# A change to a kernel

A Trainium2 kernel in raw Bass. Each change is traced through the code before it is run; then its result is given, and at the end why.

## The inputs

From the reference program:

~~~python
D_MODEL = 1024
BATCH = 1
SEQ = 128
DEPTH = 1
DEC_BATCH = 1
DEC_SEQ = 512
PAST_LEN = 256
GRID_W = 64
HEAD_DIM = 64
GROUP_W = D_MODEL // 4
D_MIX = 4 * GROUP_W
H_A = GROUP_W // HEAD_DIM
DK_A = HEAD_DIM
DV_A = HEAD_DIM
W_A = H_A * HEAD_DIM
H_B = GROUP_W // HEAD_DIM
DK_B = HEAD_DIM
DV_B = HEAD_DIM
W_B = H_B * HEAD_DIM
H_C = GROUP_W // HEAD_DIM
DK_C = HEAD_DIM
DV_C = HEAD_DIM
W_C = H_C * HEAD_DIM
W_D = GROUP_W
GDN_CONV = 5
HYENA_CONV = 3
HYENA_ORDER = 2
CHUNK = 64
HGRN_CHUNK = 16
POS_BANDS = 16
POS_DIM = 1 + 2 * POS_BANDS
FILTER_HIDDEN = 64
HYENA_TARGET = 1e-2
HYENA_FAST_DECAY = 0.3
HYENA_SLOW_DECAY = 1.5
N_EXPERTS = 64
TOP_K = 8
D_EXPERT = 128
D_SHARED = 128
ROUTED_SCALE = 2.5
EPS = 1e-6
IN_SIZES = (W_A, W_A, W_A, W_A, 2 * H_A, 2 * H_A,
            W_B, W_B, W_B, 2 * W_B,
            W_C, W_C, W_C, W_C, 2 * H_C, 2 * H_C,
            3 * W_D)
N_IN = 4 * W_A + 4 * H_A + 5 * W_B + 4 * W_C + 4 * H_C + 3 * W_D
~~~

The reference program's inputs, by name, type and shape:

~~~text
x_prompt: float32 [1, 128, 1024]
x_sample: float32 [1, 512, 1024]
c: float32 [1, 1024]
state_gdn: float32 [1, 1, 2, 4, 64, 64]
state_hgrn: float32 [1, 1, 2, 4, 64, 64]
state_mlstm_c: float32 [1, 1, 2, 4, 64, 64]
state_mlstm_n: float32 [1, 1, 2, 4, 64]
state_mlstm_m: float32 [1, 1, 2, 4]
c_ctx: float32 [1024]
norm1_g: float32 [1, 1024]
norm2_g: float32 [1, 1024]
w_mod: float32 [1, 1024, 6144]
b_mod: float32 [1, 6144]
w_in: float32 [1, 1024, 4128]
gdn_conv: float32 [1, 5, 768]
gdn_a_log: float32 [1, 2, 4]
gdn_dt_bias: float32 [1, 2, 4]
gdn_norm_g: float32 [1, 64]
hgrn_lb_logits: float32 [1, 2, 256]
hgrn_norm_g: float32 [1, 64]
mlstm_f_bias: float32 [1, 2, 4]
mlstm_norm_g: float32 [1, 64]
hyena_conv: float32 [1, 3, 768]
filt_w1: float32 [1, 33, 64]
filt_b1: float32 [1, 64]
filt_w2: float32 [1, 64, 64]
filt_b2: float32 [1, 64]
filt_w3: float32 [1, 64, 1024]
filt_freq: float32 [1, 64]
hyena_d: float32 [1, 2, 256]
w_out: float32 [1, 1024, 1024]
router_w: float32 [1, 1024, 64]
router_bias: float32 [1, 64]
exp_w_gate: float32 [1, 64, 1024, 128]
exp_w_up: float32 [1, 64, 1024, 128]
exp_w_down: float32 [1, 64, 128, 1024]
sh_w_gate: float32 [1, 1024, 128]
sh_w_up: float32 [1, 1024, 128]
sh_w_down: float32 [1, 128, 1024]
final_g: float32 [1024]
~~~

## The kernel

This version passes the check below. Parts that the changes do not touch are left out, as marked.

~~~python
import concourse.bass as bass
from concourse import mybir
from contextlib import ExitStack
import numpy as np
P = 128
D = 1024
KT = D // P
NT = 5
TOK = NT * P
SMP = 512
GW = 64
NE = 64
TOPK = 8
HD = 64
MW = 256
# ... lines 16 to 23 left out
def shape_constants():
# ... lines 25 to 38 left out
    after = np.stack([row > col, row < col], 1)
# ... lines 40 to 55 left out
    fwd5 = f5.reshape(4, P, 2 * SMP).transpose(1, 0, 2).reshape(P, -1)
    inv5 = i5.reshape(8, P, SMP).transpose(1, 0, 2).reshape(P, -1)
    inv1 = i1.reshape(2, P, P).transpose(1, 0, 2).reshape(P, -1)
    dfts = np.concatenate([fwd5, inv5, f1, inv1], 1).astype(np.float32)
    def positions(length):
# ... lines 61 to 65 left out
        feats = np.concatenate([tn[:, None], np.cos(ang), -np.sin(ang)], 1)
# ... lines 67 to 72 left out
    feats = np.ascontiguousarray(np.concatenate([fa, fb], 0).T).astype(np.float32)
    decay = np.concatenate([da, db], 0).reshape(NT, P, 2 * MW).transpose(1, 0, 2)
    decay = np.ascontiguousarray(decay).reshape(P, -1).astype(np.float32)
# ... lines 76 to 79 left out
def trunk_program(nc, T):
# ... lines 81 to 90 left out
    with ctx:
# ... lines 92 to 94 left out
        def sem(name):
            stage_sems.append(nc.alloc_semaphore(name=name))
            return stage_sems[-1]
        class Steps:
            def __init__(self, eng, name):
                self.eng, self.n = eng, 0
                self.sem = sem(name)
            def done(self, ins):
                self.n += 1
                ins.then_inc(self.sem, 1)
                self.eng.wait_ge(self.sem, self.n)
        PS = ctx.enter_context(nc.psum_tensor("PS", [P, 8, 512], F))
# ... lines 107 to 111 left out
        ident, ones, blk = at["ident"], at["ones"], at["blk"]
# ... lines 113 to 115 left out
        after = at["after"].rearrange("p (d n) -> p d n", d=2)
        ARENA = 53200 - sum(CONST_W.values())
        arena = sb("arena", ARENA)
# ... lines 119 to 124 left out
        def part(start, words):
            return arena[:, start:start + words]
        x_at, y_at, r1_at, r2_at, r3_at = region(5120), region(5120), region(15360), region(19300), region(1500)
        par_at = region(ARENA - top[0])
        par_end = [par_at]
        def small(words):
            a = par_end[0]
            par_end[0] += words
            assert par_end[0] <= ARENA, par_end[0] - ARENA
            return part(a, words)
# ... lines 135 to 147 left out
        consts_in, x_in, x_back = sem("consts_in"), sem("x_in"), sem("x_back")
        cond_in, params_in, cond_silu = sem("cond_in"), sem("params_in"), sem("cond_silu")
        mod_in = [sem("mod_in0"), sem("mod_in1")]
        mod_ready, mod_taken, scl_ready = sem("mod_ready"), sem("mod_taken"), sem("scl_ready")
        sq1_done, root1, xn_done, xT_ready = sem("sq1_done"), sem("root1"), sem("xn_done"), sem("xT_ready")
        mod2_in, mod2_ready, mod2_mul = [sem("mod2_in0"), sem("mod2_in1")], sem("mod2_ready"), sem("mod2_mul")
        mean1, hT_smp, hT_pro, hTp_done = sem("mean1"), sem("hT_smp"), sem("hT_pro"), sem("hTp_done")
# ... lines 155 to 186 left out
        w_in_sem = [sem(f"w_in{i}") for i in range(3)]
        small_in, proj_ready, proj_taken, pads_zero = sem("small_in"), sem("proj_ready"), sem("proj_taken"), sem("pads_zero")
        gdn_conv_read = sem("gdn_conv_read")
        ones_col, dve_beg = sem("ones_col"), sem("dve_beg")
        cbuf = part(x_at, 6 * CONV_W).rearrange("p (k n) -> p k n", k=6)
        sq = part(r1_at + 5120, 4 * TOK)
# ... lines 193 to 196 left out
        rows_in, rows_T, rows_zero, taps_ready = sem("rows_in"), sem("rows_T"), sem("rows_zero"), sem("taps_ready")
        rows = part(r2_at + 16700, 768)
        tapsT = small(60).rearrange("p (k r) -> p k r", k=6)
        prm_raw, prm = small(24), small(24)
        lb_row = part(x_at, 512)
        lbn = small(8)
        l2_rec, silu_done, sq_done, l2_sum, l2_eps, l2_root, k_unit = (sem(n) for n in
            ("l2_rec", "silu_done", "sq_done", "l2_sum", "l2_eps", "l2_root", "k_unit"))
        hy_conv, hy_out, tr_ready, tr_taken, prm_in = (sem(n) for n in
            ("hy_conv", "hy_out", "tr_ready", "tr_taken", "prm_in"))
        softin, softabs, softexp, softlog, scal_ready, scal_ps = (sem(n) for n in
            ("softin", "softabs", "softexp", "softlog", "scal_ready", "scal_ps"))
        spi = small(NT * 16).rearrange("p (t g h) -> p t g h", t=NT, g=4)
        spa = small(NT * 16).rearrange("p (t g h) -> p t g h", t=NT, g=4)
        beta = small(NT * 8).rearrange("p (t d h) -> p t d h", t=NT, d=2)
        gl = small(NT * 16).rearrange("p (d t w h) -> p d t w h", d=2, t=NT, w=2)
        cs = small(NT * 16).rearrange("p (d t w h) -> p d t w h", d=2, t=NT, w=2)
        tot = small(NT * 16).rearrange("p (d t w h) -> p d t w h", d=2, t=NT, w=2)
        egc = small(NT * 8).rearrange("p (d t h) -> p d t h", d=2, t=NT)
        beg = small(NT * 8).rearrange("p (d t h) -> p d t h", d=2, t=NT)
        cc = small(NT * 8).rearrange("p (d t h) -> p d t h", d=2, t=NT)
        nalog = small(8)
        scal_done, egc_done, alog_exp, beta_done, fo_done = (sem(n) for n in
            ("scal_done", "egc_done", "alog_exp", "beta_done", "fo_done"))
        lb_in, lb_e, lb_work = sem("lb_in"), sem("lb_e"), sem("lb_work")
        lbt = [part(r3_at, 512), part(r3_at + 512, 512)]
        UNITS = [(0, 4, 1), (1, 4, 1)] + [(d, n if d == 0 else 3 - n, 0) for n in range(4) for d in range(2)]
        seen = set()
        FIRST = []
        for _, t, _ in UNITS:
# ... lines 227 to 230 left out
        pool_area = {"u1": (r1_at + 8960, 6400), "u2": (x_at, 5120), "u3": (r3_at, 1500), "s": (r2_at, 3876)}
# ... lines 232 to 242 left out
        states_zero, states_in = sem("states_zero"), sem("states_in")
# ... lines 244 to 251 left out
        gel = small(4)
        (g_tn, g_lvT, g_diag, g_row, g_egb, g_x, g_dt, g_kq, g_mt, g_at, g_ms, g_lv1, g_p, g_lv2, g_t, g_bk, g_uw, g_wt, g_wTr,
         g_wT, g_ws, g_vn, g_qd, g_eld, g_el, g_kd, g_o, g_st, g_otaken, g_staken) = (sem("g_" + n) for n in (
# ... lines 255 to 263 left out
        mst = small(16).rearrange("p (s d h) -> p s d h", s=2, d=2)
        m_raw = small(8)
        mmx, mmu, mden = small(4), small(4), small(4)
        mex = small(12).rearrange("p (k h) -> p k h", k=3)
        (m_in, m_zero, m_dc, m_cb, m_qk, m_dmu, m_mb, m_x, m_eqx, m_sm, m_wd, m_eq, m_ex, m_wt, m_qd, m_kw, m_o, m_st,
         m_otaken, m_staken) = (sem("m_" + n) for n in
# ... lines 270 to 276 left out
        (h_lt, h_kt, h_x, h_xa, h_kT, h_e, h_ek, h_kTs, h_qe, h_ke, h_kd, h_lvl, h_merge, h_o, h_st, h_otaken,
         h_staken) = (sem("h_" + n) for n in "lt kt x xa kT e ek kTs qe ke kd lvl merge o st otaken staken".split())
        norm_row = small(3 * HD).rearrange("p (m n) -> p m n", m=3)
        ho_ss = small(3 * 20)
        (n_in, n_sq, n_ss, n_root, n_on, n_tr, n_taken) = (sem("n_" + x) for x in "in sq ss root on tr taken".split())
        MIX = [0, 1, 2]
        sq_at = x_at + 3840
# ... lines 284 to 289 stand in the diff
            def _(sp):
                sp.dma_start(cond[:, 0, :], T["c"].rearrange("a (p k) -> p (a k)", k=KT)).then_inc(cond_in, 16)
                sp.dma_start(cond[:, 1, :], T["c_ctx"].rearrange("(p k) -> p k", k=KT)).then_inc(cond_in, 16)
# ... lines 293 to 306 left out
                for i, n in enumerate(("gdn_dt_bias", "gdn_a_log", "mlstm_f_bias")):
# ... lines 308 to 319 left out
                for n, g in enumerate(slotted):
# ... lines 321 to 331 left out
                for name, S, w in (("state_gdn", gS, HD), ("state_hgrn", hS, HD), ("state_mlstm_c", mS, 65)):
                    for d in range(2):
                        for h in range(4):
# ... lines 335 to 337 left out
                            if w == 65:
                                sp.dma_start(S[HD * par:HD * par + HD, 0, d, pt, w * par + HD:w * par + HD + 1],
                                             T["state_mlstm_n"][0, 0, d, h].rearrange("(n a) -> n a", a=1),
                                             allow_slow_non_contiguous=True).then_inc(states_in, 16)
                for m, n in enumerate(("gdn_norm_g", "hgrn_norm_g", "mlstm_norm_g")):
                    sp.dma_start(norm_row[:, m, :], T[n].to_broadcast([P, HD])).then_inc(n_in, 16)
                y_tail = T["y_rows"].rearrange("(b p) d -> p b d", p=P)[:, TOK * TOPK // P:, :]
                sp.dma_start(y_tail, spread(at["strict"][:, 0:D], 1, NE)).then_inc(tail_out, 16)
                sp.wait_ge(g_staken, 2)
                sp.wait_ge(m_staken, 2)
                sp.wait_ge(h_staken, 2)
                for name, S, w in (("new_gdn", gS, HD), ("new_hgrn", hS, HD), ("new_c", mS, 65)):
                    for d in range(2):
                        for h in range(4):
# ... lines 352 to 354 left out
                            if w == 65:
                                sp.dma_start(T["new_n"][0, 0, d, h].rearrange("(n a) -> n a", a=1),
                                             S[HD * par:HD * par + HD, 1, d, pt, w * par + HD:w * par + HD + 1],
                                             allow_slow_non_contiguous=True).then_inc(s_out, 16)
                                sp.dma_start(T["new_m"][0, 0, d:d + 1, h:h + 1],
# ... lines 360 to 365 stand in the diff
                    pe.wait_ge(mod_in[j], 16)
                    for m in range(KT):
                        for k in range(KT):
# ... lines 369 to 388 left out
                def decay_sums():
# ... lines 390 to 393 left out
                    pe.matmul(PS[:, 6, 128:208], ones, gl.rearrange("p d t w h -> p (d t w h)"),
# ... lines 395 to 403 left out
                for n, (g, i) in enumerate(OUTPUTS):
                    name, extra, kind = GROUPS[g]
                    b0, b1 = 2 * (n % 3), 2 * (n % 3) + 1
                    if i == 0:
                        if kind == "s":
                            pe.wait_ge(small_in, 32)
                        else:
                            s = slotted.index(g)
# ... lines 412 to 420 left out
                    if kind == "f":
                        for k in range(KT):
                            pe.matmul(PS[:, b0, :], w[:, k, i * P:(i + 1) * P], hT[:, k, 0:SMP], start=(k == 0), stop=(k == KT - 1))
                        for k in range(KT):
                            mm = pe.matmul(PS[:, b1, 0:P], w[:, k, i * P:(i + 1) * P], hT[:, k, SMP:TOK],
# ... lines 426 to 435 left out
                    if n in SUM_AFTER:
                        j = SUM_AFTER.index(n)
# ... lines 438 to 440 left out
                        for m in range(KT):
                            for c in range(2):
                                a = 16 * j + 2 * m + c
                                mm = pe.matmul(PS[:, 6, a:a + 1], mod_acc[c][:, m:D:KT], ones[:, 0:1], start=True, stop=True)
# ... lines 445 to 471 left out
                def gdn_head(u):
# ... lines 473 to 478 left out
                    else:
                        pe.wait_ge(m_otaken, u)
                        pe.wait_ge(m_staken, u)
                    pe.matmul(PS[:, 0, :], ones, gDG.rearrange("p h n -> p (h n)"), start=True, stop=True).then_inc(g_row, 1)
# ... lines 483 to 489 left out
                def mlstm_rows(u, n):
                    d, t, s = UNITS[u]
                    c = slice(t * P, (t + 1) * P)
                    if n == 0:
# ... lines 494 to 496 left out
                        pe.matmul(PS[:, 0, :], ones, mDC.rearrange("p h n -> p (h n)"), start=True, stop=True).then_inc(m_cb, 1)
# ... lines 498 to 504 left out
                    elif n == 2:
                        pe.wait_ge(m_dmu, u + 1)
                        pe.matmul(PS[:, 1, :], ones, mDC.rearrange("p h n -> p (h n)"), start=True, stop=True).then_inc(m_mb, 1)
# ... lines 508 to 587 left out
                def hgrn_exponents(u, q):
                    d = UNITS[u][0]
                    if q == 0:
                        pe.wait_ge(h_lt, u + 1)
                        if u == 0:
                            pe.wait_ge(m_otaken, len(UNITS))
                            pe.wait_ge(m_staken, len(UNITS))
                            pe.wait_ge(g_staken, len(UNITS))
# ... lines 596 to 602 left out
                def hgrn_keys(u):
                    if u > 0:
                        pe.wait_ge(h_merge, (LV + 1) * (u - 1) + LV)
                    pe.matmul(PS[:, 5, 0:256], after[:, UNITS[u][0], :], hlt, start=True, stop=True).then_inc(h_xa, 1)
# ... lines 607 to 661 left out
            def _(dve):
# ... lines 663 to 793 left out
                dve.tensor_tensor(qk_flat[:, 2 * TOK:], qk_flat[:, 2 * TOK:], rq[:, 2 * TOK:], ALU.mult).then_inc(k_unit, 1)
# ... lines 795 to 829 left out
                def mlstm_step(u, n):
# ... lines 831 to 861 left out
                    elif n == 5:
# ... lines 863 to 873 left out
                        if FIRST[u]:
                            dve.tensor_tensor(out, num[:, :, 0:HD], spread(mden, 2, HD), ALU.mult).then_inc(m_otaken, 1)
                        else:
                            dve.tensor_tensor(heads(mtmp), num[:, :, 0:HD], spread(mden, 2, HD), ALU.mult).then_inc(m_otaken, 1)
                            dve.wait_ge(m_otaken, u + 1)
                            dve.tensor_tensor(out, out, heads(mtmp), ALU.add)
                    elif n == 6:
# ... lines 881 to 887 left out
                        i.then_inc(m_staken, 1)
                        dve.wait_ge(m_staken, u + 1)
# ... lines 890 to 944 left out
                for u, (d, t, s) in enumerate(UNITS):
                    end = last_token(d)
                    A4 = hAT.rearrange("p (par pt) n -> p par pt n", par=2)
                    for r in range(LV + 1):
# ... lines 949 to 953 left out
                        else:
                            dve.wait_ge(h_merge, (LV + 1) * u + r)
                            mask = strict[:, d, r - 1, :].bitcast(U32)
                            dve.copy_predicated(A4, spread(spread(mask, 1, 2), 1, 2), src).then_inc(h_merge, 1)
# ... lines 958 to 972 left out
                for i, m in enumerate(MIX):
# ... lines 974 to 976 left out
                    dve.wait_ge((g_otaken, h_otaken, m_otaken)[m], len(UNITS))
# ... lines 978 to 986 left out
                    for pt in range(2):
# ... lines 988 to 996 left out
                        dve.tensor_tensor(y[:, SMP:TOK], y[:, SMP:TOK], PS[:, b + 1, 0:P], ALU.mult).then_inc(n_taken, 1)
            @block.scalar
            def _(act):
# ... lines 1000 to 1017 left out
                def leave(dst_s, dst_p, b0, func, scale=1.0):
                    act.activation(dst_s, PS[:, b0, :], func, scale=scale)
                    act.activation(dst_p, PS[:, b0 + 1, 0:P], func, scale=scale).then_inc(proj_taken, 1)
                PRO = slice(SMP + 2, SMP + 2 + P)
                def silu_qkv():
                    act.wait_ge(gdn_conv_read, 1)
                    act.activation(qkT[:, :, 0:SMP], cbuf[:, 0:4, 0:SMP], ACT.Silu).then_inc(silu_done, 1)
                    act.activation(qkT[:, :, SMP:TOK], cbuf[:, 0:4, PRO], ACT.Silu).then_inc(silu_done, 1)
                    act.activation(vT[:, :, 0:SMP], cbuf[:, 4:6, 0:SMP], ACT.Silu).then_inc(silu_done, 1)
                    act.activation(vT[:, :, SMP:TOK], cbuf[:, 4:6, PRO], ACT.Silu).then_inc(silu_done, 1)
# ... lines 1028 to 1035 left out
                for n, (g, i) in enumerate(OUTPUTS):
# ... lines 1037 to 1055 left out
                    elif name == "qb":
                        act.activation(hqT[:, i, 0:SMP].rearrange("p (w r) -> p w r", r=SMP // GW),
                                       PS[:, b0, :].rearrange("p (r w) -> p w r", w=GW), ACT.Copy)
                        act.activation(hqT[:, i, SMP:TOK], PS[:, b0 + 1, 0:P], ACT.Copy).then_inc(proj_taken, 1)
# ... lines 1060 to 1062 left out
                    elif name == "ib":
                        act.activation(hv[:, i, :], PS[:, b0, 0:MW], ACT.Copy).then_inc(proj_taken, 1)
                    elif name == "fb":
                        act.activation(fgate[:, i, extra:extra + MW], PS[:, b0, 0:MW], ACT.Sigmoid).then_inc(proj_taken, 1)
                    elif name == "vc":
                        act.activation(mv[:, i, :, 0:HD], PS[:, b0, 0:MW].rearrange("p (h n) -> p h n", h=4),
                                       ACT.Copy).then_inc(proj_taken, 1)
                    else:
                        act.activation(smt[:, i].rearrange("p g (par pt) -> p g par pt", par=2),
                                       PS[:, b0, 0:32].rearrange("p (g pt par) -> p g par pt", pt=2, par=2),
                                       ACT.Copy).then_inc(proj_taken, 1)
                act.wait_ge(l2_rec, 5)
                act.activation(rq, rq, ACT.Sqrt).then_inc(l2_root, 1)
                def take_tokens(n):
                    dst = kv_tok[:, n, :] if n < NT else mh_tok[:, n - NT, :]
                    act.wait_ge(tr_ready, n + 1)
                    act.activation(dst, PS[:, 5 + n % 3, :], ACT.Copy).then_inc(tr_taken, 1)
# ... lines 1080 to 1083 left out
                act.activation(hy[:, :, SMP:TOK], cbuf[:, 0:4, PRO], ACT.Copy).then_inc(hy_out, 1)
                act.activation(yT[:, 6:8, 0:SMP], cbuf[:, 4:6, 0:SMP], ACT.Copy)
                act.activation(yT[:, 6:8, SMP:TOK], cbuf[:, 4:6, PRO], ACT.Copy).then_inc(hy_out, 1)
                def gdn_exps(u):
                    act.wait_ge(g_x, u + 1)
                    act.activation(gDT, gX, ACT.Exp, scale=-1.0).then_inc(g_dt, 1)
# ... lines 1090 to 1096 left out
                for u in range(len(UNITS)):
# ... lines 1098 to 1102 left out
                    act.activation(mWD, mX, ACT.Exp, scale=-1.0).then_inc(m_wd, 1)
                    act.wait_ge(m_eqx, u + 1)
                    act.activation(mDC, mDC, ACT.Exp, scale=-1.0).then_inc(m_eq, 1)
# ... lines 1106 to 1108 left out
                    act.activation(gwt.rearrange("p pt (par n) -> p pt par n", par=2), uw[:, :, :, HD:P], ACT.Copy,
                                   scale=-1.0).then_inc(g_wt, 1)
                    act.wait_ge(g_wTr, u + 1)
                    act.activation(gwT.rearrange("p pt n -> p (pt n)"), PS[:, 6, 0:256], ACT.Copy).then_inc(g_wT, 1)
                    if u + 1 < len(UNITS):
                        gdn_exps(u + 1)
                for u, (d, t, s) in enumerate(UNITS):
                    if u == 0:
                        act.wait_ge(fo_done, 1)
                        act.wait_ge(g_staken, len(UNITS))
                        act.wait_ge(m_staken, len(UNITS))
# ... lines 1120 to 1130 left out
                    act.activation(hkT, PS[:, 4, 0:256], ACT.Copy).then_inc(h_kTs, 1)
# ... lines 1132 to 1134 left out
                for i, m in enumerate(MIX):
# ... lines 1136 to 1139 left out
            def _(pool):
# ... lines 1141 to 1154 left out
                pool.memset(part(r2_at, 3088), 0.0).then_inc(states_zero, 1)
# ... lines 1156 to 1168 left out
                for u, (d, t, s) in enumerate(UNITS):
# ... lines 1170 to 1197 left out
                for u, (d, t, s) in enumerate(UNITS):
                    if u == 0:
                        pool.wait_ge(fo_done, 1)
                        pool.wait_ge(g_staken, len(UNITS))
                        pool.wait_ge(m_staken, len(UNITS))
# ... lines 1203 to 1212 left out
                    pool.wait_ge(h_kt, u + 1)
                    pool.tensor_tensor(hkd, hkd, hkt, ALU.mult).then_inc(h_kd, 1)
        nc.all_engine_barrier()
# ... lines 1216 to 1231 stand in the diff
        hdif = part(r1_at + 11520, NT * 512).rearrange("p (t o n) -> p t o n", t=NT, o=2)
        hsq = [part(x_at + 2560 + 1024 * i, 1024).rearrange("p (o s n) -> p o s n", o=2, s=2) for i in range(2)]
        rn = part(x_at, 1024).rearrange("p (s n) -> p s n", s=2)
# ... lines 1235 to 1238 left out
        z1 = part(dec_at, 2 * TOK).rearrange("p (k n) -> p k n", k=2)
        ctmp = part(dec_at + 1300, TOK)
        z1_tok = part(r1_at + 14080, NT * MW).rearrange("p (t n) -> p t n", t=NT)
        pr = [part(x_at + 3584, 1024).rearrange("p (k n) -> p k n", k=4), part(r3_at, 1024).rearrange("p (k n) -> p k n", k=4)]
        FT = [(0, f) for f in range(4)] + [(1, 0)]
        (f_in, f_dft, f_1, f_z, f_s, f_h, f_hf, f_sq, f_nrm, f_ne, f_nr, f_rn, f_sd, f_H, f_Ht, f_HC, c_Z, c_pr, c_Y, c_y,
         c_out, c_z1, c_tr, c_trt, f_row) = (sem("f_" + n) for n in
# ... lines 1246 to 1248 left out
        gate_row = part(r2_at, 4096).rearrange("p (g c n) -> p g c n", g=2, c=2)
        gdiag = [part(r2_at + 4096 + 1024 * i, 1024).rearrange("p (k n) -> p k n", k=8) for i in range(2)]
        acc = part(r2_at + 6144, 5120).rearrange("p (t n) -> p t n", t=NT)
        otmp = [part(r1_at + 13312 + 512 * i, 512) for i in range(2)]
        h2T = part(y_at, 5120).rearrange("p (k n) -> p k n", k=KT)
        rw = part(r3_at, 512).rearrange("p (k n) -> p k n", k=KT)
        rb = part(r3_at + 512, NE)
        score = part(r3_at + 576, NT * NE).rearrange("p (t n) -> p t n", t=NT)
        gate = part(r3_at + 896, NT * NE).rearrange("p (t n) -> p t n", t=NT)
        biased = small(NE)
        top8, gsum = small(8), small(8)
        fin_row = part(r1_at + 14336, 1024)
        scl2 = small(16).rearrange("p (k c) -> p k c", c=2)
        (o_w, o_x, o_rw, o_rb, o_fg, o_scl, o_gd, o_gr, o_gt, o_ps, o_mul, o_x1, n2_sq, n2_mean, n2_root, n2_xn, n2_tr, n2_s,
         n2_p, r_ps, r_sig, r_g, b_ps, b_cp) = (sem("o_" + n) for n in
         "w x rw rb fg scl gd gr gt ps mul x1 sq mean root xn tr s p rps rsig rg bps bcp".split())
        mask = part(r1_at, NT * NE).rearrange("p (t n) -> p t n", t=NT)
        h2 = xn
        U = 4
        BLOCKS = TOK * TOPK // P + NE
# ... lines 1269 to 1272 left out
        ew = [part(a, 3072) for a in (r2_at + 11264, r2_at + 14336, r1_at + 8192, r1_at + 11264)]
# ... lines 1274 to 1276 left out
        sact, sup, shid = (part(a, TOK) for a in (r2_at + 4096, r2_at + 4736, r2_at + 5376))
        keep = [r2_at + 17408]
        def kept(words):
            keep[0] += words
            assert keep[0] <= r2_at + 19300
            return part(keep[0] - words, words)
        index = kept(P + NT)
# ... lines 1284 to 1287 left out
        D1 = kept(NT * NE).rearrange("p (t n) -> p t n", t=NT)
        d8 = kept(PAIRS).rearrange("p (t k) -> p t k", t=NT)
        g8 = kept(PAIRS).rearrange("p (t k) -> p t k", t=NT)
        pick = kept(TOPK * NE).rearrange("p (k n) -> p k n", k=TOPK)
        taken = [r1_at + NT * NE]
# ... lines 1293 to 1296 left out
        off = scratch((NT + 1) * NE).rearrange("p (t n) -> p t n", t=NT + 1)
        cum = [scratch(2 * NE) for _ in range(2)]
        cmpb, ecol, ngf, erow = scratch(NE), scratch(1), scratch(1), scratch(P)
        dest, hi, lo = scratch(PAIRS), scratch(PAIRS), scratch(PAIRS)
        at_slot = [scratch(TOPK * P).rearrange("p (k n) -> p k n", k=TOPK) for _ in range(2)]
        at_block = [scratch(TOPK * (BLOCKS + 1)).rearrange("p (k n) -> p k n", k=TOPK) for _ in range(2)]
# ... lines 1303 to 1305 left out
        gact = part(r2_at + 4096, P)
        hid = [part(r2_at + 4224 + P * i, P) for i in range(2)]
        GB = 8
        back = [part(r1_at + 1024 * i, 1024) for i in range(GB)]
        fmul = part(r2_at + 11264, 1024)
        fjunk = part(r2_at + 12288, 1024)
        m_idx, m_cnt, m_off, m_hi, m_at, m_bl, m_tab, m_ecol, m_erow, m_exp, m_tok, m_dest, m_beq = (
            sem("m_" + n) for n in "idx cnt off hi at bl tab ecol erow exp tok dest beq".split())
        s_w, s_gu, s_up, s_act, s_hid, s_ps, s_acc = (sem("s_" + n) for n in "w gu up act hid ps acc".split())
        h2_out, x_col = sem("h2_out"), sem("x_col")
        e_w, e_x = [sem(f"e_w{j}") for j in range(U)], [sem(f"e_x{j}") for j in range(U)]
        e_tr, e_xT, e_gu, e_silu, e_hid, e_ps, e_y = (sem("e_" + n) for n in "tr xT gu silu hid ps y".split())
        e_out = [sem("e_out0"), sem("e_out1")]
        g_in, g_used = [sem(f"g_in{j}") for j in range(GB)], sem("g_used")
        y_all = sem("y_all")
        f_x2, f_sq2, f_mn, f_rt, f_y, y_out = (sem("f2_" + n) for n in "x2 sq mn rt y out".split())
        def group_count(eng):
            eng.wait_ge(m_exp, 1)
            return eng.value_load(block_expert[0:1, P:P + 1], min_val=0, max_val=GROUPS - LEAST) + LEAST
# ... lines 1325 to 1336 stand in the diff
                sp.wait_ge(c_trt, NT)
                sp.dma_start(w_out[:, :, :], T["w_out"].rearrange("a (k p) n -> p (a k) n", p=P)).then_inc(o_w, 16)
                sp.dma_start(xt[:, 0:4, :], T["x_sample"].rearrange("a (t p) d -> p (a t) d", p=P)).then_inc(o_x, 16)
                sp.dma_start(xt[:, 4, :], T["x_prompt"].rearrange("a p d -> p (a d)")).then_inc(o_x, 16)
                sp.dma_start(rw[:, :, :], T["router_w"].rearrange("a (p k) n -> p (a k) n", k=KT)).then_inc(o_rw, 16)
                sp.dma_start(rb, T["router_bias"].to_broadcast([P, NE])).then_inc(o_rb, 16)
# ... lines 1343 to 1350 left out
                sp.dma_start(index, T["index"]).then_inc(m_idx, 16)
                for t in range(NT):
                    sp.wait_ge(b_cp, 2 * t + 2)
                    sp.dma_start(T["h2_rows"][t * P:(t + 1) * P, :], h2[:, t, :]).then_inc(h2_out, 16)
                def load_block(b, j):
                    e = sp.value_load(block_expert[0:1, bass.ds(b, 1)], min_val=0, max_val=NE - 1)
# ... lines 1357 to 1366 left out
                sp.wait_ge(h2_out, 16 * NT)
# ... lines 1368 to 1377 left out
                    sp.wait_ge(f_y, t + 1)
                    dst = T["y_sample"].rearrange("a (t p) d -> p (a t) d", p=P)[:, t] if t < 4 else T["y_prompt"][0]
                    sp.dma_start(dst, acc[:, t, :]).then_inc(y_out, 16)
# ... lines 1381 to 1387 stand in the diff
                    pe.matmul(PS[0:HD, b, :], w, src[:, 0:SMP], start=True, stop=True)
                    pe.matmul(PS[0:HD, b + 1, 0:P], w, src[:, SMP:TOK], start=True, stop=True).then_inc(f_1, 1)
                pe.wait_ge(f_s, 2)
                for t in range(NT):
                    if t >= 2:
                        pe.wait_ge(f_hf, t - 1)
                    for o in range(2):
                        mm = pe.matmul(PS[:, 4 + 2 * (t % 2) + o, :], hid2[:, t * P:(t + 1) * P], fw3[:, 512 * o:512 * o + 512],
                                       start=True, stop=True)
                    mm.then_inc(f_h, 1)
                for t in range(NT):
                    pe.wait_ge(f_sq, t + 1)
                    for side in range(2):
                        mm = pe.matmul(PS[:, t // 4, :], ones, hsq[t % 2][:, :, side, :],
# ... lines 1402 to 1405 left out
                for i, (s, f) in enumerate(FT):
                    m, t0, nt = (fwd1, 4, 1) if s else (fwd5, 0, 4)
# ... lines 1408 to 1418 left out
                for o in range(2):
# ... lines 1420 to 1428 left out
                    for i, (s, f) in enumerate(FT):
                        m, t0, nt = (fwd1, 4, 1) if s else (fwd5, 0, 4)
# ... lines 1431 to 1444 left out
                    for pt in range(2):
                        for k in range(8):
                            mm = pe.matmul(PS[:, 4 + pt, :], spec[:, k, P * pt:P * pt + P], inv5[:, k, :], start=k == 0, stop=k == 7)
                    mm.then_inc(c_y, 1)
                    for pt in range(2):
                        for k in range(2):
                            mm = pe.matmul(PS[:, 6, P * pt:P * pt + P], spec[:, 8 + k, P * pt:P * pt + P], inv1[:, k, :],
                                           start=k == 0, stop=k == 1)
                    mm.then_inc(c_y, 1)
                for n, (g, c) in enumerate([(g, c) for g in range(2) for c in range(2)]):
# ... lines 1455 to 1457 left out
                    for half in range(2):
                        mm = pe.matmul(PS[:, 2 * (n % 2) + half, :], ones,
# ... lines 1460 to 1485 left out
                for t in range(NT):
                    if t == 4:
                        pe.wait_ge(r_sig, 1)
                    for k in range(KT):
                        mm = pe.matmul(PS[:, 4 + t % 4, 0:NE], h2T[:, k, t * P:(t + 1) * P], rw[:, k, :], start=k == 0, stop=k == KT - 1)
                    mm.then_inc(r_ps, 1)
                for n in range(2 * NT):
                    t, half = n // 2, n % 2
                    if n >= 4:
                        pe.wait_ge(b_cp, n - 3)
# ... lines 1496 to 1501 stand in the diff
                    for half in range(2):
                        for k in range(KT):
# ... lines 1504 to 1514 stand in the diff
                        pe.wait_ge(s_hid, 1)
                    if n >= 2:
                        pe.wait_ge(s_acc, n - 1)
# ... lines 1518 to 1522 left out
                for t in range(NT):
                    pe.wait_ge(m_at, t + 1)
                    pe.wait_ge(m_bl, t + 1)
                    for k in range(TOPK):
                        mm = pe.matmul(PS[:, 6, 0:BLOCKS + 1], at_slot[t % 2][:, k, :], at_block[t % 2][:, k, :],
# ... lines 1528 to 1550 left out
                pe.wait_ge(m_tok, 1)
# ... lines 1552 to 1565 left out
            def _(dve):
# ... lines 1567 to 1571 left out
                for i in range(2):
                    b = 2 * i
                    dve.wait_ge(f_1, i + 1)
                    dve.tensor_scalar(fz[:, 0:SMP], PS[0:HD, b, :], fcol[:, 2 * i:2 * i + 1], fcol[:, 1:2], ALU.add, ALU.mult)
                    dve_order.done(dve.tensor_scalar(fz[:, SMP:TOK], PS[0:HD, b + 1, 0:P], fcol[:, 2 * i:2 * i + 1], fcol[:, 1:2],
                                                     ALU.add, ALU.mult))
                    dve_order.done(dve.tensor_scalar(fn, fz, 1.0 / TWO_PI, MAGIC, ALU.mult, ALU.add))
                    dve_order.done(dve.tensor_scalar(fn, fn, MAGIC, None, ALU.subtract))
                    dve_order.done(dve.scalar_tensor_tensor(out=fz, in0=fn, scalar=-HI, in1=fz, op0=ALU.mult, op1=ALU.add))
# ... lines 1581 to 1586 stand in the diff
                        i = dve.tensor_tensor(hf[:, t, o].rearrange("p s n -> p (s n)"), PS[:, 4 + 2 * (t % 2) + o, :],
                                              decay[:, t, :], ALU.mult)
                    i.then_inc(f_hf, 1)
# ... lines 1590 to 1597 left out
                for i, (s, f) in enumerate(FT):
# ... lines 1599 to 1608 left out
                for o in range(2):
                    for i, (s, f) in enumerate(FT):
# ... lines 1611 to 1621 left out
                    for s in range(2):
                        dve.wait_ge(c_y, 2 * o + s + 1)
                        for pt in range(2):
                            cols = slice(0, SMP) if s == 0 else slice(SMP, TOK)
# ... lines 1626 to 1644 left out
                for n, (g, c) in enumerate(GR):
# ... lines 1646 to 1673 left out
                dve.wait_ge(r_sig, NT)
                dve.wait_ge(o_rb, 16)
                for t in range(NT):
# ... lines 1677 to 1683 left out
                    dve.tensor_scalar(gate[:, t, :], gate[:, t, :], gsum[:, 0:1], 2.5, ALU.mult, ALU.mult).then_inc(r_g, 1)
                    dve.wait_ge(r_g, t + 1)
                dve.wait_ge(m_idx, 16)
# ... lines 1687 to 1689 left out
                dve.wait_ge(m_cnt, 1)
                for t in range(NT):
                    dve.tensor_tensor(off[:, t + 1, :], off[:, t, :], PS[:, 7, t * NE:(t + 1) * NE], ALU.add).then_inc(m_off, 1)
# ... lines 1693 to 1730 left out
                for t in range(NT):
                    if t >= 2:
                        dve.wait_ge(m_tab, t - 1)
                    dve.tensor_tensor(at_block[t % 2][:, :, :], spread(index[:, 0:BLOCKS + 1], 1, TOPK),
                                      spread(hi[:, t * TOPK:(t + 1) * TOPK], 2, BLOCKS + 1), ALU.is_equal).then_inc(m_beq, 1)
# ... lines 1736 to 1739 left out
                dve.tensor_copy(slot_token, PS[:, 6, 0:BLOCKS + 1]).then_inc(m_tok, 1)
# ... lines 1741 to 1763 left out
                for t in range(NT):
                    dve_order.done(dve.tensor_tensor(pick[:, :, :], spread(D1[:, t, :], 1, TOPK), spread(d8[:, t, :], 2, NE), ALU.is_equal))
# ... lines 1766 to 1786 left out
            def _(act):
# ... lines 1788 to 1793 left out
                for t in range(NT):
                    act.wait_ge(c_tr, t + 1)
                    act.activation(z1_tok[:, t, :], PS[:, t % 2, 0:256], ACT.Copy).then_inc(c_trt, 1)
# ... lines 1797 to 1804 left out
                for k in range(KT):
                    act.wait_ge(n2_tr, k + 1)
                    act.activation(h2T[:, k, SMP:TOK], PS[:, 2 + k % 2, 0:P], ACT.Identity, scale=scl2[:, k, 1:2],
                                   bias=modT[:, 3, k, 1:2]).then_inc(n2_p, 1)
                for t in range(NT):
                    act.wait_ge(r_ps, t + 1)
                    act.activation(score[:, t, :], PS[:, 4 + t % 4, 0:NE], ACT.Sigmoid).then_inc(r_sig, 1)
                for n in range(2 * NT):
# ... lines 1813 to 1815 left out
                    act.activation(dst, PS[:, n % 4, :].rearrange("p (k q) -> p k q", k=4), ACT.Copy).then_inc(b_cp, 1)
# ... lines 1817 to 1819 left out
                act.activation(sup.rearrange("p (b n) -> p b n", b=2), PS[:, 2:4, 0:320], ACT.Copy).then_inc(s_up, 1)
                for n in range(2 * NT):
                    t, half = n // 2, n % 2
                    act.wait_ge(s_ps, n + 1)
                    act.activation(acc[:, t, 512 * half:512 * half + 512], PS[:, 4 + half, :], ACT.Copy).then_inc(s_acc, 1)
                def copy_xT(b, j):
                    act.wait_ge(e_tr, b + 1)
                    act.activation(xT[j % 2].rearrange("p (h k) n -> p h (k n)", h=2), PS[:, 0:2, :], ACT.Copy).then_inc(e_xT, 1)
                def silu(b, first=False):
                    act.wait_ge(e_gu, b + 1)
# ... lines 1830 to 1835 stand in the diff
                for j in range(U):
                    copy_xT(j, j)
                    silu(j, j == 0)
# ... lines 1839 to 1849 left out
            def _(pool):
# ... lines 1851 to 1860 left out
                for o in range(2):
                    for i, (s, f) in enumerate(FT):
# ... lines 1863 to 1873 left out
                    w = slice(512 * half, 512 * half + 512)
                    pool.wait_ge(o_mul, n + 1)
                    pool.tensor_tensor(xt[:, t, w], xt[:, t, w], otmp[half], ALU.add).then_inc(o_x1, 1)
# ... lines 1877 to 1887 stand in the diff
                    if not first:
                        pool.wait_ge(e_tr, b - (U - 2))
                    pool.wait_ge(x_col, b + 1)
                    pool.tensor_copy(token_col[(j + 1) % U], slot_token[:, bass.ds(b + 1, 1)]).then_inc(x_col, 1)
                    pool.indirect_dma_start(xg[j], None, T["h2_rows"], bass.IndirectOffsetOnAxis(token_col[j], 0)).then_inc(e_x[j], 16)
# ... lines 1893 to 1906 left out
_IN = ['x_prompt', 'x_sample', 'c', 'state_gdn', 'state_hgrn', 'state_mlstm_c', 'state_mlstm_n',
       'state_mlstm_m', 'c_ctx', 'norm1_g', 'norm2_g', 'w_mod', 'b_mod', 'w_in', 'gdn_conv', 'gdn_a_log',
       'gdn_dt_bias', 'gdn_norm_g', 'hgrn_lb_logits', 'hgrn_norm_g', 'mlstm_f_bias', 'mlstm_norm_g',
       'hyena_conv', 'filt_w1', 'filt_b1', 'filt_w2', 'filt_b2', 'filt_w3', 'filt_freq', 'hyena_d',
# ... lines 1911 to 1915 left out
def kernel(**inputs):
# ... lines 1917 to 1919 left out
    arrays, T = {}, {}
    for name in _IN:
        a = np.ascontiguousarray(inputs[name])
        arrays["in_" + name] = a
        T[name] = nc.dram_tensor("in_" + name, a.shape, mybir.dt.float32, kind="ExternalInput").ap()
    for name, a in zip(("masks", "dfts", "feats", "decay"), shape_constants()):
        arrays["const_" + name] = a
        T[name] = nc.dram_tensor("const_" + name, a.shape, mybir.dt.float32, kind="ExternalInput").ap()
    for name, shape in _OUT:
        T[name] = nc.dram_tensor("out_" + name, shape, mybir.dt.float32, kind="ExternalOutput").ap()
    arrays["const_index"] = index = token_numbers()
    T["index"] = nc.dram_tensor("const_index", index.shape, mybir.dt.float32, kind="ExternalInput").ap()
    T["h2_rows"] = nc.dram_tensor("h2_rows", (TOK, D), mybir.dt.float32).ap()
    T["y_rows"] = nc.dram_tensor("y_rows", ((TOK * TOPK // P + NE) * P, D), mybir.dt.float32).ap()
# ... lines 1934 to 1936 left out
~~~

## The check

Each version is built for the chip and then run in the instruction-level simulator with its race detector on. The run must end, and the outputs must be finite and agree with the reference within bounds. A version can fail by a data race, a semaphore race, a deadlock, NaN or inf, wrong values, a read of memory that it has not written, or a refusal by the build. The simulator fills memory that was never written with NaN and refuses most reads of bytes that still belong to an earlier tile.

## Change 1, to the kernel above

~~~diff
--- before.py
+++ after.py
@@ -284,6 +284,17 @@
         osq = part(sq_at, NT * MW)
         osq4 = osq.rearrange("p (h n) -> p h n", n=HD)
         tail_out = sem("tail_out")
+        dft_at = r2_at + 3900
+        fwd5 = part(dft_at, 4096).rearrange("p (t n) -> p t n", t=4)
+        inv5 = part(dft_at + 4096, 4096).rearrange("p (t n) -> p t n", t=8)
+        fwd1 = part(dft_at + 8192, 256).rearrange("p (t n) -> p t n", t=1)
+        inv1 = part(dft_at + 8448, 256).rearrange("p (t n) -> p t n", t=2)
+        dec_at = dft_at + 8704
+        decay = part(dec_at, NT * 512).rearrange("p (t n) -> p t n", t=NT)
+        feats = part(dec_at + 2560, TOK)[0:33]
+        fw1, fw2, fw3 = part(r3_at, HD)[0:33], part(r3_at + 64, HD)[0:HD], part(r3_at + 128, 1024)[0:HD]
+        fcol = small(3)[0:HD]
+        filt_in = sem("filt_in")
         s_out = sem("s_out")
         with nc.Block() as block:
             @block.sync
@@ -360,6 +371,15 @@
                                              mst[0:1, 1, d, 2 * par + pt:2 * par + pt + 1]).then_inc(s_out, 16)
                 sp.wait_ge(s_out, 16 * 40)
                 sp.wait_ge(tail_out, 16)
+                sp.wait_ge(m_otaken, len(UNITS))
+                sp.wait_ge(m_staken, len(UNITS))
+                sp.dma_start(feats, T["feats"]).then_inc(filt_in, 16)
+                sp.dma_start(fw1, T["filt_w1"].rearrange("a k n -> (a k) n")).then_inc(filt_in, 16)
+                sp.dma_start(fw2, T["filt_w2"].rearrange("a k n -> (a k) n")).then_inc(filt_in, 16)
+                sp.dma_start(fw3, T["filt_w3"].rearrange("a k n -> (a k) n")).then_inc(filt_in, 16)
+                for i, n in enumerate(("filt_b1", "filt_freq", "filt_b2")):
+                    sp.dma_start(fcol[:, i:i + 1], T[n].rearrange("a n -> n a"), allow_slow_non_contiguous=True).then_inc(filt_in, 16)
+                sp.wait_ge(filt_in, 16 * 7)
             @block.tensor
             def _(pe):
                 def mod_block(j):
@@ -1216,16 +1236,6 @@
         nc.clear_and_free_semaphores(stage_sems)
         stage_sems.clear()
         nc.all_engine_barrier()
-        dft_at = r2_at + 3900
-        fwd5 = part(dft_at, 4096).rearrange("p (t n) -> p t n", t=4)
-        inv5 = part(dft_at + 4096, 4096).rearrange("p (t n) -> p t n", t=8)
-        fwd1 = part(dft_at + 8192, 256).rearrange("p (t n) -> p t n", t=1)
-        inv1 = part(dft_at + 8448, 256).rearrange("p (t n) -> p t n", t=2)
-        dec_at = dft_at + 8704
-        decay = part(dec_at, NT * 512).rearrange("p (t n) -> p t n", t=NT)
-        feats = part(dec_at + 2560, TOK)[0:33]
-        fw1, fw2, fw3 = part(r3_at, HD)[0:33], part(r3_at + 64, HD)[0:HD], part(r3_at + 128, 1024)[0:HD]
-        fcol = small(3)[0:HD]
         fz, fn, hid1, hid2 = (part(x_at + TOK * i, TOK)[0:HD] for i in range(4))
         hf = part(r1_at, NT * 1024).rearrange("p (t o s n) -> p t o s n", t=NT, o=2, s=2)
         hsum = part(r1_at + 8960, NT * 512).rearrange("p (t o n) -> p t o n", t=NT, o=2)
@@ -1325,12 +1335,6 @@
         with nc.Block() as block:
             @block.sync
             def _(sp):
-                sp.dma_start(feats, T["feats"]).then_inc(f_in, 16)
-                sp.dma_start(fw1, T["filt_w1"].rearrange("a k n -> (a k) n")).then_inc(f_in, 16)
-                sp.dma_start(fw2, T["filt_w2"].rearrange("a k n -> (a k) n")).then_inc(f_in, 16)
-                sp.dma_start(fw3, T["filt_w3"].rearrange("a k n -> (a k) n")).then_inc(f_in, 16)
-                for i, n in enumerate(("filt_b1", "filt_freq", "filt_b2")):
-                    sp.dma_start(fcol[:, i:i + 1], T[n].rearrange("a n -> n a"), allow_slow_non_contiguous=True).then_inc(f_in, 16)
                 sp.dma_start(decay.rearrange("p t n -> p (t n)"), T["decay"]).then_inc(f_in, 16)
                 sp.dma_start(part(dft_at, 8704), T["dfts"]).then_inc(f_dft, 16)
                 sp.wait_ge(c_z1, 8)
@@ -1381,7 +1385,6 @@
                 sp.wait_ge(y_out, 16 * NT)
             @block.tensor
             def _(pe):
-                pe.wait_ge(f_in, 16 * 8)
                 for i, (w, src, b) in enumerate(((fw1, feats, 0), (fw2, hid1, 2))):
                     if i:
                         pe.wait_ge(f_s, 1)
@@ -1496,6 +1499,12 @@
                     for k in range(4):
                         mm = pe.transpose(PS[:, n % 4, k * P:(k + 1) * P], h2T[:, 4 * half + k, t * P:(t + 1) * P], ident)
                     mm.then_inc(b_ps, 1)
+                def count():
+                    pe.wait_ge(r_sig, NT)
+                    pe.wait_ge(r_g, NT)
+                    mask_all = mask.rearrange("p t n -> p (t n)")
+                    pe.matmul(PS[:, 6, 0:NT * NE], after[:, 1, :], mask_all, start=True, stop=True)
+                    pe.matmul(PS[:, 7, 0:NT * NE], ones, mask_all, start=True, stop=True).then_inc(m_cnt, 1)
                 pe.wait_ge(s_w, 48)
                 pe.wait_ge(b_cp, 2 * NT)
                 for w, b in ((eg[1], 0), (eu[1], 2)):
@@ -1504,11 +1513,8 @@
                             mm = pe.matmul(PS[:, b + half, 0:320], w[:, k, :], h2T[:, k, 320 * half:320 * half + 320],
                                            start=k == 0, stop=k == KT - 1)
                     mm.then_inc(s_gu, 1)
-                pe.wait_ge(r_sig, NT)
-                pe.wait_ge(r_g, NT)
-                mask_all = mask.rearrange("p t n -> p (t n)")
-                pe.matmul(PS[:, 6, 0:NT * NE], after[:, 1, :], mask_all, start=True, stop=True)
-                pe.matmul(PS[:, 7, 0:NT * NE], ones, mask_all, start=True, stop=True).then_inc(m_cnt, 1)
+                    if b == 0:
+                        count()
                 for n in range(2 * NT):
                     t, half = n // 2, n % 2
                     if n == 0:
@@ -1581,6 +1587,7 @@
                     dve_order.done(dve.scalar_tensor_tensor(out=fz, in0=fn, scalar=-LO, in1=fz, op0=ALU.mult, op1=ALU.add))
                     dve.tensor_scalar(fz, fz, 3.1415925, -3.1415925, ALU.min, ALU.max).then_inc(f_z, 1)
                     dve.wait_ge(f_s, i + 1)
+                dve.wait_ge(f_in, 16)
                 for t in range(NT):
                     dve.wait_ge(f_h, t + 1)
                     for o in range(2):
@@ -1830,6 +1837,11 @@
                     if not first:
                         act.wait_ge(e_hid, b)
                     act.activation(gact, PS[:, 2, 0:P], ACT.Silu).then_inc(e_silu, 1)
+                act.wait_ge(m_idx, 16)
+                for t in range(NT):
+                    act.wait_ge(m_beq, t + 1)
+                    act.activation(at_block[t % 2].rearrange("p k n -> p (k n)"), at_block[t % 2].rearrange("p k n -> p (k n)"),
+                                   ACT.Copy, scale=index[:, P + t:P + t + 1]).then_inc(m_bl, 1)
                 groups = group_count(act)
                 act.wait_ge(m_tok, 1)
                 act.wait_ge(s_hid, 1)
@@ -1877,11 +1889,6 @@
                 pool.wait_ge(s_act, 1)
                 pool.wait_ge(s_up, 1)
                 pool.tensor_tensor(shid, sact, sup, ALU.mult).then_inc(s_hid, 1)
-                pool.wait_ge(m_idx, 16)
-                for t in range(NT):
-                    pool.wait_ge(m_beq, t + 1)
-                    pool.tensor_scalar(at_block[t % 2][:, :, :], at_block[t % 2][:, :, :], index[:, P + t:P + t + 1], None,
-                                       ALU.mult).then_inc(m_bl, 1)
                 pool.wait_ge(m_tok, 1)
                 pool.wait_ge(h2_out, 16 * NT)
                 def fetch_x(b, j, first=False):
~~~

### Trace

1. The diff, hunk by hunk.
 - The DFT, decay and filter views move before the first Block. A new semaphore `filt_in` appears, and `fcol` takes three words of `small`.
 - First-Block SP gains two waits on `m_otaken` and `m_staken`, seven loads and a wait for 112.
 - The old view definitions go.
 - Second-Block SP loses the seven loads. Only the decay load still increments `f_in`.
 - PE loses `pe.wait_ge(f_in, 16 * 8)`.
 - PE's count matmuls (banks 6 and 7) become `count()`, called after the `b == 0` shared-expert group.
 - DVE gains `dve.wait_ge(f_in, 16)` before the filter loop.
 - ACT gains five in-place scalings of `at_block[t % 2]`, incrementing `m_bl`. Pool loses its five.

2. Addresses of the early loads. `dft_at = r2_at + 3900` and `dec_at = r2_at + 12604`. `decay` covers words 12604 to 15164 of r2, and `feats` covers 15164 to 15804. `fw1`, `fw2` and `fw3` cover r3 words 0 to 64, 64 to 128 and 128 to 1152. The large `fwd5`, `inv5` and `decay` views are only named early. Their DMAs stay in the second Block, so only r2 15164 to 15804, r3 0 to 1152 and `fcol` are written early. `rows` starts at r2 16700, and area "s" ends at r2 3876. Both are disjoint from `feats`.

3. Can r3 still be in use when SP writes it? `lbt` uses r3 0 to 1024, and `pool_area["u3"]` is all 1500 words. SP waits for `g_staken`, `m_staken` and `h_staken` at 2, then `s_out` at 640, then both m counters at `len(UNITS)` = 2 + 8 = 10. `h_staken` at 2 means HGRN units 0 and 1 have run. At `u == 0` their PE work waits for `m_otaken`, `m_staken` and `g_staken` at 10, and ACT and Pool wait for `fo_done`, `g_staken` and `m_staken`. So GDN and mLSTM work on u3 is finished, as is any gate preparation before `fo_done`.
 What may still run is HGRN units 2 to 9 and the head norms. The printed norm scratch is `sq_at = x_at + 3840`, 1280 words in x, outside r3. HGRN unit buffers are in lines left out, as are the tiles near r2 15164. No printed line puts a live HGRN tile there, so no fault is shown, though a residual risk remains.

4. Do the new waits end? `m_otaken` gets one increment per unit at `n == 5`, on either branch of `FIRST[u]`. `m_staken` gets one at `n == 6`. Both reach 10 over ten units, and neither producer waits for SP's new loads. The loads number four plus three, so `filt_in` reaches 7 × 16 = 112. The only wait is for the full total. The Trainium skill's DMA page says that only the full increment means the data has landed, and a wait for the total of all DMAs sharing the semaphore meets that. Closed.

5. Is `fcol` still unique? Its allocation stays after `ho_ss`, before `biased`. The hunk around the barrier shows no reset of `par_end`, so the total of small words is unchanged. `at`, `T` and `part` exist before the new lines. The moved names stay in the same function scope, so `z1` and `ctmp` still find `dec_at`. `filt_in` adds one semaphore and is appended to `stage_sems`. SP has waited it out before the barrier and the clear. The total number of semaphores cannot be formed from the printed lines.

6. Who orders the filter reads now? PE's first matmul reads `fw1` and `feats` with no wait of its own. SP waits for 112 before leaving the first Block, then `nc.all_engine_barrier()` stands between the Blocks. The same chain covers `fcol`, read by DVE in its `tensor_scalar`. The decay DMA ends exactly where `feats` begins, so it does not disturb it.

7. Is every reader of `f_in` data covered? The decay load brings it to 16. DVE waits for 16 before the loop that reads `decay[:, t, :]`. The two earlier DVE trips read only `fcol` and PSUM. A hidden wait for 128 elsewhere would hang, but the printed ones are consistent: PE's is removed and DVE's asks for 16. DVE lines 1567 to 1571 are left out and not guessed at.

8. `count()` placement. For `b = 0` PE fills banks 0 and 1 and increments `s_gu`, then waits for `r_sig` at 5 and `r_g` at 5. Bank 6 held router trip 2 and bank 7 trip 3, and both are read by ACT before `r_sig` reaches 5. The `r_g` wait is the one that previously covered the mask. The second group then uses banks 2 and 3, already behind `b_cp` at 10. Could DVE need the second `s_gu` before `r_g`? The printed `r_g` loop needs `r_sig` and `o_rb`, both earlier. DVE waits for `m_cnt` after it. `m_cnt` still comes from the bank 7 matmul, after bank 6 in PE program order. The Trainium skill's TensorE page states that matmuls complete in program order. No cycle.

9. The ACT replacement. `at_block[t % 2]` is 8 × 105 words (BLOCKS = 40 + 64 = 104), contiguous, so `p k n -> p (k n)` gives 840 columns. The scale is `index[:, P + t:P + t + 1]`, one fp32 word per partition, columns 128 to 132 of a 133-word `index`. The ScalarE page allows a `[128,1]` scale pointer and an SBUF destination. Is it legal together with `Copy`? The kernel elsewhere pairs a pointer scale with `Identity` and a number with `Copy`. `Identity` there also has a pointer bias, which the new call does not. The page names plain copy and multiply on this engine and restricts neither, but gives no explicit statement for this pair. The value is 0 or 1 times a token number below 640 in fp32 FMA, so the table needs only a copy. `act.wait_ge(m_idx, 16)` covers `index`.

10. Rotation by hand. At t = 0 DVE writes slot 0 and `m_beq` becomes 1. ACT scales it and `m_bl` becomes 1; PE reads it after `m_bl` 1. At t = 2 DVE waits for `m_tab` 1, which follows PE's read of slot 0 and so ACT's write. At t = 4 DVE waits for `m_tab` 3, ACT waits for `m_beq` 5 and PE for `m_bl` 5. Reading and writing the same elements in place has matching patterns, so no element is read after another's write.

11. A deadlock through ACT's queue? ACT reaches the scaling after ten `s_acc` increments. PE's down projection comes before its table loop, and needs `s_hid` from Pool and `s_acc` from ACT. Pool's `s_hid` comes before its removed block and needs only `s_act` and `s_up`, which ACT issues earlier. DVE's `m_beq` needs `m_cnt`, which now comes sooner. `group_count(act)` and `m_tok` stand after ACT's loop. Pool now goes from `s_hid` to `m_tok`, which still follows all five tables. No printed cycle.

12. Weighing. No certain fault appears. The riskiest new access is the early write of `fw3` and `feats` into r3 and r2 while late HGRN units run. GDN and mLSTM uses there are closed by `sp.wait_ge(h_staken, 2)` with `sp.wait_ge(m_otaken, len(UNITS))`; a hidden HGRN tile there would be a data race. Second is `Copy` with a pointer scale. The forecast is a pass.

Verdict before the run: it passes the check (chance of passing: 77 in 100).

### Result

The version passed the check.

## Why change 1 passed

A near version failed with a data race:

~~~text
RaceCondition: Single-core race (core 0)
READ(arena) without proper synchronization with prior op WRITE(arena) that updates f_in to 16, but this READ only waited on f_in >= 0 since its last clear or decrement (16 increments before that are not counted). The prior op is SDMA packets on HWDGE queue of SP (qSPDynamicHW) engines 0,1,2,3,4,5,6,7,8,9,10,11,12,13,14,15 (#151 on engine 0).
Prior Instruction I-6374 :  SP DMACopy out=[dt.float32@arena_set+38204:[[48464, 128], [1, 2560]]] in=[dt.float32@const_decay_set:[[2560, 128], [1, 2560]]] queue=qSPDynamicHW mode=Copy oob_is_err=True cce_op=AluOpType.bypass single_packet=False ant_dge_precooked=True  update:S[f_in]+=16
[cut]
~~~

From that version to this one:

~~~diff
--- before.py
+++ after.py
@@ -1588,4 +1588,5 @@
                     dve.tensor_scalar(fz, fz, 3.1415925, -3.1415925, ALU.min, ALU.max).then_inc(f_z, 1)
                     dve.wait_ge(f_s, i + 1)
+                dve.wait_ge(f_in, 16)
                 for t in range(NT):
                     dve.wait_ge(f_h, t + 1)
@@ -1889,4 +1890,6 @@
                 pool.wait_ge(s_up, 1)
                 pool.tensor_tensor(shid, sact, sup, ALU.mult).then_inc(s_hid, 1)
+                pool.wait_ge(m_tok, 1)
+                pool.wait_ge(h2_out, 16 * NT)
                 def fetch_x(b, j, first=False):
                     if not first:
~~~

The easiest place to break was the decay load. It stays in the second Block as `sp.dma_start(decay.rearrange("p t n -> p (t n)"), T["decay"]).then_inc(f_in, 16)`, while the change deletes `pe.wait_ge(f_in, 16 * 8)`. That PE wait had protected DVE indirectly: eight loads had to land before PE's filter matmuls, and DVE waits for `f_h` from PE before it reads `decay[:, t, :]`. With it gone, `f_h` says nothing about the decay DMA. The new `dve.wait_ge(f_in, 16)` before that loop restores the order. One DMA now increments `f_in`, so 16 is its full total.

The near version lacks that line. It also lacks Pool's waits for `m_tok` and `h2_out`, but the message names neither semaphore, and neither wait bears on `f_in`. Its message names I-6374, an SP copy from `const_decay_set` with 2560 elements per partition that updates `f_in` to 16, and a read that waited only on `f_in >= 0`. The reader is cut off; likely it is the DVE multiply by `decay[:, t, :]`. The rule, from the message and the DMA page, is that a DMA's full completion increment shows that its data has landed, and in the near version this reader was not ordered after it.

The seven moved loads are covered separately by `sp.wait_ge(filt_in, 16 * 7)` and `nc.all_engine_barrier()`. The race detector accepted the early r2 and r3 writes and the ACT scaling. Neither has been run on a chip.

The trace in hindsight. The forecast was right. Step 7 decided it: it pairs the one remaining `f_in` load with DVE's wait for 16 before `decay` is read. Step 12 nevertheless ranked the r3 and r2 writes as riskiest.

Step 7 is false in "The two earlier DVE trips read only `fcol` and PSUM": they also read `fn` and `fz`, which are in the x region. The conclusion about `decay` stands.

Step 3 rested on left-out HGRN tiles and step 9 on no explicit statement for `Copy` with a pointer scale. The pass settles both for the build and simulator only. It also settles the semaphore total left open in step 5 and the possible hidden `f_in` wait in step 7.

To carry over. When loads are moved off a shared semaphore and its wait is deleted, list each load that still increments it, and check that every engine reading that data, even one ordered only through the deleted wait, is ordered after the new full total, by its own wait or through another engine's.
